# A change to a kernel

A Trainium2 kernel in Tile for eight cores. Each change is traced through the code before it is run; then its result is given, and at the end why.

## The inputs

From the reference program:

~~~python
D_MODEL = 1024
BATCH = 1
SEQ = 256
DEPTH = 2
CTX_LEN = 256
GRID_W = 64
NORM_EPS = 1e-6
N_BRANCHES = 3
GLA_HEADS = 4
GLA_DK = D_MODEL // (2 * GLA_HEADS)
GLA_DV = D_MODEL // GLA_HEADS
GLA_QK = GLA_HEADS * GLA_DK
GLA_V = GLA_HEADS * GLA_DV
GLA_RANK = 16
GLA_TEMP = 16.0
GLA_CHUNK = 64
HEAD_DIM = 128
ATT_Q_HEADS = D_MODEL // HEAD_DIM
ATT_KV_HEADS = ATT_Q_HEADS // 4
ATT_GROUP = ATT_Q_HEADS // ATT_KV_HEADS
ATT_Q = ATT_Q_HEADS * HEAD_DIM
ATT_KV = ATT_KV_HEADS * HEAD_DIM
ROPE_THETA = 10000.0
Q_BLOCK = 128
LRU_WIDTH = D_MODEL
LRU_BLOCKS = 8
LRU_BW = LRU_WIDTH // LRU_BLOCKS
LRU_C = 8.0
LRU_CONV = 4
LRU_CONV_LEFT = 2
D_FF = 2816
FFN_CONV = 3
FFN_CONV_LEFT = 1
IN_SPLITS = (GLA_QK, GLA_QK, GLA_V, GLA_V, GLA_RANK, GLA_RANK,
             ATT_Q, ATT_KV, ATT_KV, LRU_WIDTH, LRU_WIDTH, N_BRANCHES * D_MODEL)
D_IN = 2 * GLA_QK + 2 * GLA_V + 2 * GLA_RANK + ATT_Q + 2 * ATT_KV + 2 * LRU_WIDTH + N_BRANCHES * D_MODEL
~~~

The reference program's inputs, by name, type and shape, before any split over the cores:

~~~text
x: bfloat16 [1, 256, 1024]
c: bfloat16 [1, 1024]
ctx: bfloat16 [1, 256, 1024]
c_ctx: bfloat16 [1024]
w_ada: bfloat16 [2, 1024, 6144]
b_ada: bfloat16 [2, 6144]
norm_gains: bfloat16 [2, 4, 1024]
w_in: bfloat16 [2, 1024, 9760]
gla_w_decay: bfloat16 [2, 2, 16, 512]
gla_b_decay: bfloat16 [2, 2, 512]
gla_norm_g: bfloat16 [2, 1024]
att_q_norm_g: bfloat16 [2, 128]
att_k_norm_g: bfloat16 [2, 128]
lru_conv_w: bfloat16 [2, 4, 1024]
lru_conv_b: bfloat16 [2, 1024]
lru_w_gates: bfloat16 [2, 2, 2, 8, 128, 128]
lru_b_gates: bfloat16 [2, 2, 2, 1024]
lru_lambda: bfloat16 [2, 2, 1024]
w_branch: bfloat16 [2, 3, 1024, 1024]
w_out: bfloat16 [2, 1024, 1024]
ffn_w_up: bfloat16 [2, 1024, 5632]
ffn_conv_w: bfloat16 [2, 3, 5632]
ffn_conv_b: bfloat16 [2, 5632]
ffn_w_down: bfloat16 [2, 2816, 1024]
~~~

## The kernel

This version passes the check below.

~~~python
import math
import ml_dtypes
import numpy as np
import concourse.bass as bass
from concourse import mybir
BF = mybir.dt.bfloat16
F32 = mybir.dt.float32
U8 = mybir.dt.uint8
ALU = mybir.AluOpType
AF = mybir.ActivationFunctionType
ET = mybir.EngineType
AX = mybir.AxisListType
ALL = ("core_a", "core_b", "hbm")
G8 = [list(range(8))]
D = 1024
EPS = 1e-6
MTS = (128, 128, 96)
NF, NB = 13, 14
def input_shard_spec():
    return {
        "w_ada": (None, None, ALL),
        "b_ada": (None, ALL),
        "lru_conv_w": (None, None, ALL),
        "lru_conv_b": (None, ALL),
        "lru_w_gates": (None, None, None, ALL, None, None),
        "lru_b_gates": (None, None, None, ALL),
        "lru_lambda": (None, None, ALL),
        "w_branch": (None, None, None, ALL),
        "gla_w_decay": (None, None, None, ("core_a", "core_b")),
        "gla_b_decay": (None, None, ("core_a", "core_b")),
        "gla_norm_g": (None, ALL),
        "w_out": (None, ALL, None),
        "ffn_w_down": (None, ALL, None),
    }
def _consts():
    bf = ml_dtypes.bfloat16
    ident = np.eye(128, dtype=np.float32).astype(bf)
    d = np.arange(128)
    axis, half, j = d // 64, (d % 64) // 32, d % 32
    n = np.arange(256)
    pos = np.stack([n // 64, n % 64]).astype(np.float32)
    inv = (1.0 / (np.float32(10000.0) ** (np.arange(0, 64, 2, dtype=np.float32) / 64))).astype(np.float32)
    ang = pos[axis] * inv[j][:, None]
    rope = np.concatenate([np.cos(ang), np.sin(ang)], axis=1).astype(bf)
    rot = np.zeros((128, 128), np.float32)
    for i in range(128):
        if half[i] == 0:
            rot[i + 32, i] = -1.0
        else:
            rot[i - 32, i] = 1.0
    s = np.arange(128)[:, None]
    t = np.arange(128)[None, :]
    mf = np.tile((t >= s).astype(np.uint8), (1, 4))
    mb = np.tile((t <= s).astype(np.uint8), (1, 4))
    p = np.arange(128)
    hs = ((p[:, None] // 32 == p[None, :] // 32) & (p[:, None] % 16 == p[None, :] % 16)).astype(np.float32)
    return hs, ident, rope, rot.astype(bf), np.concatenate([mf, mb], axis=1)
def kernel(tc, ins, outs):
    nc = tc.nc
    V, S, P, PE, SP = nc.vector, nc.scalar, nc.gpsimd, nc.tensor, nc.sync
    hs_np, ident_np, rope_np, rot_np, mask_np = _consts()
    d_hs = nc.inline_tensor(hs_np, name="c_hs")
    d_id = nc.inline_tensor(ident_np, name="c_ident")
    d_rope = nc.inline_tensor(rope_np, name="c_rope")
    d_rot = nc.inline_tensor(rot_np, name="c_rot")
    d_mask = nc.inline_tensor(mask_np, name="c_mask")
    pid = SP.partition_id()
    from contextlib import ExitStack
    es = ExitStack()
    with es:
        cst = es.enter_context(tc.sbuf_pool(name="cst", bufs=1))
        wp = es.enter_context(tc.sbuf_pool(name="wp", bufs=1))
        ap_ = es.enter_context(tc.sbuf_pool(name="act", bufs=1))
        tmp = es.enter_context(tc.sbuf_pool(name="tmp", bufs=1))
        sm = es.enter_context(tc.sbuf_pool(name="sm", bufs=3))
        ps = es.enter_context(tc.psum_pool(name="ps", bufs=8))
        def ft(name):
            return tmp.tile([128, 512], F32, name=name, tag="F", bufs=NF)
        def bt(name):
            return tmp.tile([128, 512], BF, name=name, tag="B", bufs=NB)
        def bank(dt=F32, shape=None, name="pst"):
            return ps.tile(shape or [128, 512], dt, name=name, tag="bank")
        wada = {}
        wada[0] = wp.tile([128, 8, 768], BF, name="wada")
        def ada_part(l, h_):
            return wada[l][:, 4 * h_:4 * h_ + 4, :], ins["w_ada"][l, 512 * h_:512 * h_ + 512, :].rearrange("(k p) c -> p k c", p=128)
        o_, i_ = ada_part(0, 0)
        P.dma_start(out=o_, in_=i_)
        xin = bt("xin")
        prow = cst.tile([92, 128], BF, name="prow")
        ident = cst.tile([128, 128], BF, name="ident")
        pida = S.partition_id()
        for t_ in range(2):
            for h_ in range(2):
                for q_, n_, p_, src in ((SP, 0, pid, "x"), (S, 64, pida, "ctx")):
                    xo = q_.snap(128 * t_ + 16 * p_)
                    r_ = n_ + 32 * t_ + 16 * h_
                    q_.dma_start(out=xin[r_:r_ + 16, :], in_=ins[src][0, bass.ds(xo, 16), 512 * h_:512 * h_ + 512])
        P.dma_start(out=ident[:], in_=d_id[:, :])
        hsum = cst.tile([128, 128], F32, name="hsum")
        P.dma_start(out=hsum[:], in_=d_hs[:, :])
        o_, i_ = ada_part(0, 1)
        P.dma_start(out=o_, in_=i_)
        SP.dma_start(out=prow[0:8, :], in_=ins["c"][0, :].rearrange("(k p) -> k p", p=128))
        S.dma_start(out=prow[8:16, :], in_=ins["c_ctx"][:].rearrange("(k p) -> k p", p=128))
        SP.dma_start(out=prow[16:28, :], in_=ins["b_ada"].rearrange("l (i q) -> (l i) q", i=6))
        S.dma_start(out=prow[28:92, :], in_=ins["norm_gains"].rearrange("l g (k p) -> (l g k) p", p=128))
        es.enter_context(tc.manual_schedule(engines={ET.Activation, ET.PE, ET.SP, V.engine}))
        def hold_(t, hold):
            if hold is not None:
                V.tensor_copy(t, hold)
        def load_ada(l, hold=None):
            t = wp.tile([128, 8, 768], BF, name="wada")
            hold_(t[0:1, 0, 0:1], hold)
            wada[l] = t
            for h_ in range(2):
                o_, i_ = ada_part(l, h_)
                SP.dma_start(out=o_, in_=i_)
        offs = {
            "lr": 3072, "lx": 4640 + 128 * pid, "q": 128 * (pid // 2), "k": 512 + 128 * (pid // 2),
            "v0": 1024 + 128 * pid, "v1": 1024 + 128 * (pid + 1 - 2 * (pid % 2)), "av": 4384 + 128 * (pid // 4),
            "aq": 3104 + 128 * pid, "ak": 4128 + 128 * (pid // 4), "ly": 5664 + 128 * pid, "r": 2048 + 128 * pid,
            "g0": 6688 + 128 * pid, "g1": 7712 + 128 * pid, "g2": 8736 + 128 * pid,
        }
        win, wbr, wout, wup, wdn = {}, {}, {}, {}, {}
        snapped = {}
        wlr = [cst.tile([128, 8, 128], BF, name="w_lr%d" % l) for l in range(2)]
        for t in wlr:
            P.memset(t[:, :, 32:128], 0.0)
        def load_seg(l, n_, hold=None):
            w_ = {"lr": 32, "vv": 384}.get(n_, 128)
            t = wlr[l] if n_ == "lr" else wp.tile([128, 8, w_], BF, name="w_" + n_)
            win[l, n_] = t
            hold_(t[0:1, 0, 0:1], hold)
            for j, m_ in enumerate(("v0", "v1", "av") if n_ == "vv" else (n_,)):
                if m_ not in snapped:
                    snapped[m_] = offs[m_] if isinstance(offs[m_], int) else SP.snap(offs[m_])
                cw = min(w_, 128)
                SP.dma_start(
                    out=t[:, :, 128 * j:128 * j + cw],
                    in_=ins["w_in"][l, :, bass.ds(snapped[m_], cw)].rearrange("(k p) c -> p k c", p=128),
                )
        def load_br(l, hold=None):
            t = wp.tile([128, 3, 8, 128], BF, name="wbr")
            wbr[l] = t
            hold_(t[0:1, 2, 0, 0:1], hold)
            for i in (2, 1, 0):
                SP.dma_start(out=t[:, i], in_=ins["w_branch"][l, i].rearrange("(k p) c -> p k c", p=128))
        def load_out(l):
            t = wp.tile([128, D], BF, name="wout")
            wout[l] = t
            SP.dma_start(out=t[:], in_=ins["w_out"][l])
        up_off = SP.snap(352 * pid)
        def load_up(l, hold=None):
            t = wp.tile([128, 8, 2, 352], BF, name="wup")
            wup[l] = t
            hold_(t[0:1, 0, 0, 0:1], hold)
            for gv in range(2):
                SP.dma_start(
                    out=t[:, :, gv, :],
                    in_=ins["ffn_w_up"][l, :, bass.ds(up_off + 2816 * gv, 352)].rearrange("(k p) c -> p k c", p=128),
                )
        def load_dn(l):
            t = wp.tile([128, 3, D], BF, name="wdn")
            wdn[l] = t
            SP.dma_start(out=t[:, 0:2, :], in_=ins["ffn_w_down"][l, 0:256, :].rearrange("(m p) c -> p m c", p=128))
            SP.dma_start(out=t[0:96, 2, :], in_=ins["ffn_w_down"][l, 256:352, :])
        load_seg(0, "lr")
        load_seg(0, "lx")
        lrow = cst.tile([32, 128], BF, name="lrow")
        for r0, r1, src in (
            (0, 8, ins["lru_conv_w"].rearrange("l t p -> (l t) p")),
            (10, 18, ins["lru_b_gates"].rearrange("l d g p -> (l d g) p")),
            (18, 22, ins["lru_lambda"].rearrange("l d p -> (l d) p")),
            (22, 26, ins["gla_b_decay"].rearrange("l d p -> (l d) p")),
            (8, 10, ins["lru_conv_b"][:, :]),
            (26, 28, ins["gla_norm_g"][:, :]),
            (28, 30, ins["att_q_norm_g"][:, :]),
            (30, 32, ins["att_k_norm_g"][:, :]),
        ):
            SP.dma_start(out=lrow[r0:r1, :], in_=src)
        wdec = cst.tile([32, 2, 2, 128], BF, name="wdec")
        V.memset(wdec[:], 0.0)
        for dd in range(2):
            SP.dma_start(out=wdec[16 * dd:16 * dd + 16, :, dd, :], in_=ins["gla_w_decay"][:, dd].rearrange("l r c -> r l c"))
        ones = cst.tile([128, 128], BF, name="ones")
        V.memset(ones[:], 1.0)
        zeros = cst.tile([128, 512], BF, name="zeros")
        V.memset(zeros[:], 0.0)
        atf = cst.tile([128, 512], BF, name="atf")
        atb = cst.tile([128, 512], BF, name="atb")
        V.memset(atf[:], 0.0)
        V.memset(atb[:], 0.0)
        xpad = cst.tile([128, 2, 260], BF, name="xpad")
        V.memset(xpad[:], 0.0)
        epsc = cst.tile([128, 4], F32, name="epsc")
        V.memset(epsc[:, 0:1], EPS)
        V.memset(epsc[:, 1:2], 128.0 * EPS)
        V.memset(epsc[:, 2:3], 1e-18)
        V.memset(epsc[:, 3:4], -math.log(4.0))
        X = cst.tile([128, 512], F32, name="X")
        def allgather(dst, src, pattern, n=16):
            with tc.collective(replica_groups=G8, shared_outs=[dst], sems=1) as c:
                (r,) = c.sems
                c.remote_dma_broadcast_einops(dst, src, remote_sem=r, repeat=pattern)
                c.wait_inc(r, n, acquire=[dst])
        def alltoall(dst, src, pattern, n=16):
            with tc.collective(replica_groups=G8, shared_outs=[dst], sems=1) as c:
                (r,) = c.sems
                c.remote_dma_broadcast_einops(dst, src, remote_sem=r, rearrange=pattern)
                c.wait_inc(r, n, acquire=[dst])
        tset = lambda n_: S.preload_act_table_set(n_)
        SET_A, SET_B, SET_S, SET_C, SET_G = "natural_log_exp_and_others", "exp_and_others", "softplus", "silu_and_others", "gelu_apprx_tanh_and_others"
        def act(out, in_, f, **kw):
            return S.activation(out, in_, f, **kw)
        def row_rstd(ss, n, scale):
            p_ = bank(name="p_hs")
            w_ = ss.shape[-1]
            for j in range(w_):
                PE.matmul(p_[0:n, 0:1], hsum[0:n, 0:n], ss[:, j:j + 1], start=(j == 0), stop=(j == w_ - 1))
            u = sm.tile([128, 1], F32, name="rs_u")
            act(u[0:n, :], p_[0:n, 0:1], AF.Ln, scale=scale, bias=epsc[0:n, 0:1])
            r = sm.tile([128, 1], F32, name="rs_r")
            act(r[0:n, :], u[0:n, :], AF.Exp, scale=-0.5)
            return r[0:n, :]
        def warm(n):
            p_ = bank(name="p_warm")
            for _ in range(n):
                PE.matmul(p_[:], ones[:], zeros[:], start=True, stop=True)
        def exchange(parts):
            with tc.collective(replica_groups=G8, shared_outs=[d_ for d_, _ in parts], sems=len(parts)) as c:
                rs_ = list(c.sems)
                for r_, (d_, s_) in zip(rs_, parts):
                    c.remote_dma_broadcast_einops(d_, s_, remote_sem=r_, repeat="R p f -> S p R f")
                for r_, (d_, s_) in zip(rs_, parts):
                    c.wait_inc(r_, 16, acquire=[d_])
        def norm_send(src, n, extra=None, nwarm=11, w0=6, w1=3, mid=None):
            sq = bt("sq")
            ss = sm.tile([128, 1], F32, name="ss")
            act(sq[0:n, :], src, AF.Square, accum_out=ss[0:n, :])
            if mid is not None:
                mid()
            warm(w0)
            r = row_rstd(ss[0:n, :], n, 1.0 / 1024.0)
            warm(w1)
            xh = bt("xh")
            V.tensor_scalar(xh[0:n, :], src, r, None, ALU.mult)
            pt = bank(BF, [128, 4, 128], name="psT")
            for k in range(4):
                PE.transpose(pt[:, k, 0:n], xh[0:n, 128 * k:128 * k + 128], ident[0:n, 0:n])
            nj = n // 32
            mine = tmp.tile([128, 4 * n], BF, name="hTmine%d" % nj, bufs=1)
            V.tensor_copy(mine[:].rearrange("p (k t) -> p k t", k=4), pt[:, :, 0:n])
            al = ap_.tile([128, 8, 4 * n], BF, name="hTall", tag="hTall")
            parts = [(al[:], mine[:])]
            if extra is not None:
                parts.append(extra())
            exchange(parts)
            warm(nwarm)
            return al[:].rearrange("p r (k j h a) -> p r k j h a", k=4, h=2, a=16), nj
        def modulated(al_nj, A, Sh):
            al, nj = al_nj
            hN = ap_.tile([128, 8, 128 * nj], BF, name="hN", tag="hN")
            for k in range(8):
                for s in range(nj // 2):
                    t_ = 128 * (nj - 2) if s == 0 else 0
                    o = hN[:, k, t_:t_ + 256].rearrange("p (j r a) -> p j r a", j=2, r=8)
                    i_ = al[:, :, k % 4, 2 * s:2 * s + 2, k // 4, :].rearrange("p r j a -> p j r a")
                    if k in (2, 5):
                        act(o, i_, AF.Identity, scale=A[:, k, s:s + 1], bias=Sh[:, k, s:s + 1])
                    else:
                        V.tensor_scalar(o, i_, A[:, k, s:s + 1], Sh[:, k, s:s + 1], ALU.mult, ALU.add)
            return hN
        tset(SET_A)
        warm(14)
        par = cst.tile([128, 92], F32, name="par")
        silc = cst.tile([128, 8, 2], BF, name="silc")
        bada = lambda l: par[:, 16 + 6 * l:22 + 6 * l]
        gain = lambda l, g: par[:, 28 + 32 * l + 8 * g:36 + 32 * l + 8 * g]
        def conditioning():
            p_par = bank(BF, [128, 92], name="p_par")
            PE.transpose(p_par[:], prow[:], ident[0:92, 0:92])
            V.tensor_copy(par[:], p_par[:])
            ec = sm.tile([128, 16], F32, name="ec")
            ncl = sm.tile([128, 16], F32, name="ncl")
            V.tensor_scalar(ncl[:], par[:, 0:16], -1.0, 80.0, ALU.mult, ALU.min)
            act(ec[:], ncl[:], AF.Exp)
            V.tensor_scalar(ec[:], ec[:], 1.0, None, ALU.add)
            V.reciprocal(ec[:], ec[:])
            V.tensor_tensor(silc[:].rearrange("p k s -> p s k"), ec[:].rearrange("p (s k) -> p s k", s=2),
                            par[:, 0:16].rearrange("p (s k) -> p s k", s=2), ALU.mult)
        def mod_part(l):
            p_ = bank(F32, [128, 6, 2], name="psmod")
            mine = sm.tile([128, 6, 2], F32, name="mm", bufs=1)
            for j in range(6):
                for k in range(8):
                    PE.matmul(p_[:, j, :], wada[l][:, k, 128 * j:128 * j + 128], silc[:, k, :], start=(k == 0), stop=(k == 7))
            V.tensor_tensor(mine[:], p_[:], bada(l).unsqueeze(2).broadcast_to([128, 6, 2]), ALU.add)
            m = cst.tile([128, 8, 12], F32, name="mods", bufs=2)
            return m, mine
        def mod_view(m):
            return m[:].rearrange("p r f -> p (r f)").rearrange("p (v k s) -> p v k s", v=6, k=8)
        def scale_vec(m, j, l, g, name):
            A = cst.tile([128, 8, 2], F32, name=name)
            V.scalar_tensor_tensor(A[:], m[:, j], 1.0, gain(l, g).unsqueeze(2).broadcast_to([128, 8, 2]), ALU.add, ALU.mult)
            return A[:]
        def row_prep(m, j, l, g, fac, name):
            bv = sm.tile([128, 8, 2], F32, name="bv")
            V.scalar_tensor_tensor(bv[:], m[:, j], fac, gain(l, g).unsqueeze(2).broadcast_to([128, 8, 2]), ALU.mult, ALU.mult)
            be = tmp.tile([128, 4, 4, 2, 16], BF, name="bexp", bufs=2)
            for j_ in range(4):
                V.tensor_copy(be[:, :, j_], bv[:, :, j_ // 2].rearrange("p (h k) -> p k h", h=2).unsqueeze(3).broadcast_to([128, 4, 2, 16]))
            return be, name
        def row_vec(be, name):
            p_ = bank(name="p_bv")
            for k in range(4):
                PE.matmul(p_[:, 128 * k:128 * k + 128], be[:, k].rearrange("p j h a -> p (j h a)"), ident[:], start=True, stop=True)
            B = cst.tile([128, 512], BF, name=name)
            act(B[:], p_[:], AF.Copy)
            return B
        par_ = {}
        def derived():
            p_lp = bank(BF, [128, 32], name="p_lp")
            PE.transpose(p_lp[:], lrow[:], ident[0:32, 0:32])
            lpar = cst.tile([128, 32], F32, name="lpar")
            V.tensor_copy(lpar[:], p_lp[:])
            hbg = cst.tile([128, 2, 4], F32, name="hbg")
            V.tensor_scalar(hbg[:], lpar[:, 10:18].rearrange("p (l g) -> p l g", l=2), 0.5, None, ALU.mult)
            nbd = cst.tile([128, 2, 2], F32, name="nbd")
            V.tensor_scalar(nbd[:], lpar[:, 22:26].rearrange("p (l d) -> p l d", l=2), -1.0, None, ALU.mult)
            g8 = cst.tile([128, 2, 1], F32, name="g8")
            V.tensor_scalar(g8[:], lpar[:, 26:28].unsqueeze(2), 0.5, None, ALU.mult)
            gkn = cst.tile([128, 2], F32, name="gkn")
            V.tensor_scalar(gkn[:], lpar[:, 30:32], math.sqrt(128.0), None, ALU.mult)
            tset(SET_S)
            coef = cst.tile([128, 2, 2], F32, name="coef")
            ncoef = cst.tile([128, 2, 2], F32, name="ncoef")
            lsp = sm.tile([128, 2, 2], F32, name="lsp")
            act(lsp[:], lpar[:, 18:22].rearrange("p (l d) -> p l d", l=2), AF.Softplus, scale=-1.0)
            V.tensor_scalar(coef[:], lsp[:], -4.0, None, ALU.mult)
            V.tensor_scalar(ncoef[:], lsp[:], 4.0, None, ALU.mult)
            cdiag = cst.tile([128, 2, 4, 128], BF, name="cdiag")
            def make_cdiag(l):
                for k in range(4):
                    V.tensor_scalar(cdiag[:, l, k, :], ident[:], lpar[:, 4 * l + k:4 * l + k + 1], None, ALU.mult)
            make_cdiag(0)
            par_.update(lpar=lpar, hbg=hbg, nbd=nbd, g8=g8, gkn=gkn, coef=coef, ncoef=ncoef, cdiag=cdiag, make_cdiag=make_cdiag)
        def mods0():
            mt_["t"], mine = mod_part(0)
            derived()
            return mt_["t"][:], mine[:].rearrange("p a b -> p (a b)")
        mt_ = {}
        h0 = norm_send(xin[:], 128, mods0, 8, 2, 3, conditioning)
        V.tensor_copy(X[:], xin[:])
        m0t = mt_["t"]
        lpar, hbg, nbd, g8, gkn, coef, ncoef, make_cdiag = (par_[n_] for n_ in ("lpar", "hbg", "nbd", "g8", "gkn", "coef", "ncoef", "make_cdiag"))
        cdiag = par_["cdiag"]
        conv_b = lambda l: lpar[:, 8 + l:9 + l]
        qn_g = lambda l: lpar[:, 28 + l:29 + l]
        m0 = mod_view(m0t)
        A1, S1 = scale_vec(m0, 1, 0, 0, "A1_0"), m0[:, 0]
        late = m0t[0:1, 7, 0:1]
        rot = cst.tile([128, 128], BF, name="rot")
        rope = cst.tile([128, 2, 256], BF, name="rope")
        mask = cst.tile([128, 2, 512], U8, name="mask")
        wg = cst.tile([128, 2, 4, 128], BF, name="wg")
        for n_ in ("aq", "ak", "q", "k", "vv", "ly", "r", "g2", "g1", "g0"):
            load_seg(0, n_, late if n_ == "aq" else None)
            if n_ == "k":
                SP.dma_start(out=rot[:], in_=d_rot[:, :])
                SP.dma_start(out=rope[:], in_=d_rope[:, :].rearrange("p (a b) -> p a b", a=2))
            if n_ == "vv":
                SP.dma_start(out=mask[:], in_=d_mask[:, :].rearrange("p (a b) -> p a b", a=2))
                for l in range(2):
                    SP.dma_start(out=wg[:, l], in_=ins["lru_w_gates"][l, :, :, 0].rearrange("d g i j -> i (d g) j"))
        load_br(0)
        load_out(0)
        frow = cst.tile([8, 2, 352], BF, name="frow")
        fsl = lambda ap: ap.rearrange("r (v c) -> r v c", v=2)[:, :, bass.ds(up_off, 352)]
        SP.dma_start(out=frow[0:6], in_=fsl(ins["ffn_conv_w"].rearrange("l t c -> (l t) c")))
        SP.dma_start(out=frow[6:8], in_=fsl(ins["ffn_conv_b"]))
        load_up(0)
        load_dn(0)
        fpar = cst.tile([128, 6, 8], F32, name="fpar")
        def make_fpar():
            p_f = bank(BF, [128, 6, 8], name="p_f")
            for gv in range(2):
                for m in range(3):
                    w_ = MTS[m]
                    PE.transpose(p_f[0:w_, 3 * gv + m, :], frow[:, gv, 128 * m:128 * m + w_], ident[0:8, 0:8])
            for gv in range(2):
                V.tensor_copy(fpar[:, 3 * gv:3 * gv + 2, :], p_f[:, 3 * gv:3 * gv + 2, :])
                V.tensor_copy(fpar[0:96, 3 * gv + 2, :], p_f[0:96, 3 * gv + 2, :])
        rows = {}
        prep = {}
        def mods_prep(l, m):
            prep[l] = (row_prep(m, 2, l, 1, 0.5, "B1_%d" % l), scale_vec(m, 4, l, 2, "A2_%d" % l), m[:, 3], row_prep(m, 5, l, 3, 1.0, "B2_%d" % l))
        def mods_rest(l):
            b1, a2, s2, b2 = prep[l]
            rows[l] = (row_vec(*b1), a2, s2, row_vec(*b2))
        hin = h0
        pend = ["lr", "lx", "aq", "ak", "q", "k", "vv", "ly", "r", "g2", "g1", "g0"]
        def next_segs(l, n, hold):
            if l == 0:
                for i in range(n):
                    load_seg(1, pend.pop(0), hold if i == 0 else None)
        for l in range(2):
            last = l == 1
            t0 = 256 if last else 0
            nt = 512 - t0
            hN = modulated(hin, A1, S1)
            if l == 1:
                load_br(1, hN[0:1, 7, 0:1])
                load_out(1)
                load_up(1)
                load_dn(1)
            def lhs_tok(k, i):
                return hN[:, k, 128 * i:128 * i + 128]
            def proj(*names, need=False):
                f0 = t0 if need else 0
                ps_ = [bank(name="pj_" + n_) for n_ in names]
                for k in range(8):
                    for n_, p_ in zip(names, ps_):
                        PE.matmul(p_[:, f0:], win[l, n_][:, k, :], hN[:, k, f0:], start=(k == 0), stop=(k == 7))
                return ps_ if len(names) > 1 else ps_[0]
            def bk(name):
                return tmp.tile([128, 512], BF, name=name, bufs=1)
            p_lr, p_lx = proj("lr", "lx")
            lr = bt("lr")[0:32, :]
            V.tensor_copy(lr, p_lr[0:32, :])
            act(xpad[:, :, 2:258], p_lx[:].rearrange("p (s t) -> p s t", s=2), AF.Copy)
            p_aq = proj("aq", need=True)
            sps = []
            for dd in range(2):
                p_z = bank(name="pz%d" % dd)
                PE.matmul(p_z[:], wdec[:, l, dd, :], lr, start=True, stop=True)
                sp_ = ft("sp%d" % dd)
                act(sp_[:], p_z[:], AF.Softplus, scale=-1.0, bias=nbd[:, l, dd:dd + 1])
                sps.append(sp_)
            tset(SET_A)
            c0t = ft("cumf")
            V.tensor_tensor_scan(c0t[:], sps[0][:], zeros[:], 0.0, ALU.add, ALU.add)
            c1t = tmp.tile([128, 513], F32, name="cumb", bufs=1)
            V.memset(c1t[:, 0:1], 0.0)
            V.tensor_tensor_scan(c1t[:, 1:513], sps[1][:], zeros[:], 0.0, ALU.add, ALU.add)
            if l == 0:
                mods_prep(0, m0)
            p_ak = proj("ak")
            qk = {}
            def qk_sq(nm, p_, f0):
                sq = bt("asq")
                act(sq[:, f0:], p_[:, f0:], AF.Square)
                p_s = bank(name="p_ss")
                PE.matmul(p_s[:, f0:], ones[:], sq[:, f0:], start=True, stop=True)
                return p_s
            def qk_norm(nm, p_, p_s, gap, f0):
                ln = ft("aln")
                act(ln[:, f0:], p_s[:, f0:], AF.Ln, bias=epsc[:, 1:2])
                rr = ft("arr")
                act(rr[:, f0:], ln[:, f0:], AF.Exp, scale=-0.5)
                qk[nm] = xn = bk("xn" + nm)
                V.scalar_tensor_tensor(xn[:, f0:], p_[:, f0:], gap, rr[:, f0:], ALU.mult, ALU.mult)
            def midsub(dst, src, mids):
                V.tensor_tensor(dst[:].rearrange("p (n t) -> p n t", n=4), src.rearrange("p (n t) -> p n t", n=4), mids, ALU.subtract)
            df = ft("df")
            db = ft("db")
            mids_f = c0t[:].rearrange("p (n t) -> p n t", n=4)[:, :, 63:64]
            mids_b = c1t[:, 0:512].rearrange("p (n t) -> p n t", n=4)[:, :, 64:65]
            midsub(df, c0t[:], mids_f.broadcast_to([128, 4, 128]))
            midsub(db, c1t[:, 0:512], mids_b.broadcast_to([128, 4, 128]))
            dec = sm.tile([128, 6], F32, name="dec")
            mf_ = c0t[:].rearrange("p (n t) -> p n t", n=4)[:, :, 63]
            mb_ = c1t[:, 0:512].rearrange("p (n t) -> p n t", n=4)[:, :, 64]
            P.tensor_tensor(dec[:, 0:3], mf_[:, 1:4], mf_[:, 0:3], ALU.subtract)
            P.tensor_tensor(dec[:, 3:4], mb_[:, 1:2], mb_[:, 0:1], ALU.subtract)
            P.tensor_tensor(dec[:, 4:5], c1t[:, 512:513], mb_[:, 3:4], ALU.subtract)
            P.tensor_tensor(dec[:, 4:5], dec[:, 4:5], mb_[:, 0:1], ALU.add)
            P.tensor_tensor(dec[:, 5:6], mb_[:, 3:4], mb_[:, 2:3], ALU.subtract)
            p_q = proj("q", need=True)
            ps_q = qk_sq("q", p_aq, t0)
            ps_k = qk_sq("k", p_ak, 0)
            p_k = proj("k")
            qk_norm("q", p_aq, ps_q, qn_g(l), t0)
            qk_norm("k", p_ak, ps_k, gkn[:, l:l + 1], 0)
            E = {}
            for dd, src, sg in ((0, df, -1.0), (1, db, 1.0)):
                ek = ft("ek%d" % dd)
                act(ek[:], src[:], AF.Exp, scale=-sg / 16.0)
                eq = ft("eq%d" % dd)
                act(eq[:, t0:], src[:, t0:], AF.Exp, scale=sg / 16.0)
                E[dd] = (eq, ek)
            dece = sm.tile([128, 6], F32, name="dece")
            act(dece[:], dec[:], AF.Exp, scale=-1.0 / 16.0)
            qd, ki = [], []
            def decayed(dd):
                k_ = bt("ki%d" % dd)
                V.tensor_tensor(k_[:], p_k[:], E[dd][1][:], ALU.mult)
                q_ = bk("qd%d" % dd)
                V.scalar_tensor_tensor(q_[:, t0:], p_q[:, t0:], 128.0 ** -0.5, E[dd][0][:, t0:], ALU.mult, ALU.mult)
                qd.append(q_)
                ki.append(k_)
            vt = tmp.tile([128, 4, 384], BF, name="vt", bufs=1)
            def v_tile(i):
                p_v = bank(name="p_v")
                for k in range(8):
                    PE.matmul(p_v[:, 0:384], lhs_tok(k, i), win[l, "vv"][:, k, :], start=(k == 0), stop=(k == 7))
                act(vt[:, i, :], p_v[:, 0:384], AF.Copy)
            p_xc = bank(name="p_xc")
            for k in range(4):
                PE.matmul(p_xc[:].rearrange("p (s t) -> p s t", s=2), cdiag[:, l, k, :], xpad[:, :, k:k + 256], start=(k == 0), stop=(k == 3))
            xc = bk("xc")
            act(xc[:], p_xc[:], AF.Identity, bias=conv_b(l))
            tset(SET_B)
            tg = {}
            def lru_gates(dd):
                for g in range(2):
                    p_g = bank(name="p_gate")
                    PE.matmul(p_g[:], wg[:, l, 2 * dd + g, :], xc[:], start=True, stop=True)
                    t = (ft if g == 0 else bt)("tg%d%d" % (dd, g))
                    act(t[:], p_g[:], AF.Tanh, scale=0.5, bias=hbg[:, l, 2 * dd + g:2 * dd + g + 1])
                    tg[dd, g] = t
            la, lt = {}, {}
            def lru_coef(dd, part=None):
                if part != 1:
                    lt[dd] = ft("lt%d" % dd)
                    act(lt[dd][:], tg[dd, 0][:], AF.Tanh, scale=ncoef[:, l, dd:dd + 1], bias=ncoef[:, l, dd:dd + 1])
                if part != 0:
                    la[dd] = ft("la%d" % dd)
                    act(la[dd][:], tg[dd, 0][:], AF.Exp, scale=coef[:, l, dd:dd + 1], bias=coef[:, l, dd:dd + 1])
            gxs, m2s = {}, {}
            def lru_m2(dd):
                gxs[dd] = gx = bt("gx%d" % dd)
                V.scalar_tensor_tensor(gx[:], tg[dd, 1][:], 1.0, xc[:], ALU.add, ALU.mult)
                a2 = ft("a2")
                V.tensor_tensor(a2[:], la[dd][:], la[dd][:], ALU.mult)
                m2s[dd] = m2 = ft("m2%d" % dd)
                V.scalar_tensor_tensor(m2[:], a2[:], 1.0, lt[dd][:], ALU.add, ALU.mult)
            decayed(0)
            decayed(1)
            v_tile(0)
            lru_gates(0)
            rp = {}
            for nm in "qk":
                p_rot = bank(name="p_rot")
                PE.matmul(p_rot[:, 0:256], rot[:], qk[nm][:, 256:512], start=True, stop=True)
                t1 = bt("rp1")[:, 0:256]
                V.tensor_tensor(t1, qk[nm][:, 256:512], rope[:, 0, :], ALU.mult)
                rp[nm] = (p_rot, t1)
            for nm in "qk":
                p_rot, t1 = rp[nm]
                t2 = bt("rp2")[:, 0:256]
                V.tensor_tensor(t2, p_rot[:, 0:256], rope[:, 1, :], ALU.mult)
                V.tensor_tensor(qk[nm][:, 256:512], t1, t2, ALU.add)
            v_tile(1)
            lru_gates(1)
            lru_coef(0)
            n0 = t0 // 128
            v_tile(2)
            PT = ap_.tile([128, 4, 512], BF, name="PT", tag="shD")
            scs = {}
            tiles = range(3, n0 - 1, -1)
            for i in tiles:
                nk = 256 if i < 2 else 512
                p_s = bank(name="p_sc")
                PE.matmul(p_s[:, 0:nk], qk["q"][:, 128 * i:128 * i + 128], qk["k"][:, 0:nk], start=True, stop=True)
                nm_ = sm.tile([128, 1], F32, name="nmax", bufs=4)
                V.tensor_reduce(nm_[:], p_s[:, 0:nk], op=ALU.max, axis=AX.X, negate=True)
                pr = bt("prob")
                sm_ = sm.tile([128, 1], F32, name="ssum", bufs=4)
                act(pr[:, 0:nk], p_s[:, 0:nk], AF.Exp, bias=nm_[:], accum_out=sm_[:])
                scs[i] = (nk, pr, sm_)
            p_as = []
            for dd in range(2):
                p_a = bank(name="p_att")
                for n in range(n0, 4):
                    sl = slice(128 * n, 128 * n + 128)
                    PE.matmul(p_a[:, sl], ki[dd][:, sl], qd[dd][:, sl], start=True, stop=True)
                p_as.append(p_a)
            p_kt = bank(BF, [128, 6, 128], name="p_kt")
            order = [(0, 0), (0, 1), (0, 2), (1, 1), (1, 0), (1, 3)]
            for j, (dd, n) in enumerate(order):
                PE.transpose(p_kt[:, j, :], ki[dd][:, 128 * n:128 * n + 128], ident[:])
            kt_ = tmp.tile([128, 6, 128], BF, name="kt_", bufs=1)
            V.tensor_copy(kt_[:], p_kt[:])
            for dd, at in ((0, atf), (1, atb)):
                V.copy_predicated(at[:, t0:], mask[:, dd, t0:], p_as[dd][:, t0:])
            v_tile(3)
            p_y = proj("ly", need=True)
            lru_coef(1, part=0)
            y2 = ft("y2")
            act(y2[:, t0:], p_y[:, t0:], AF.Square)
            lru_coef(1, part=1)
            pns = {}
            for i in tiles:
                nk, pr, sm_ = scs[i]
                ri = sm.tile([128, 1], F32, name="rinv")
                V.reciprocal(ri[:], sm_[:])
                pns[i] = pn = bt("probn")
                V.tensor_scalar(pn[:, 0:nk], pr[:, 0:nk], ri[:], None, ALU.mult)
            T = {}
            prev = {}
            def state(st):
                p_u = bank(name="p_u")
                for dd in range(2):
                    j = 3 * dd + st
                    o = p_u[:, 256 * dd:256 * dd + 256]
                    PE.matmul(o, kt_[:, j, :], vt[:, order[j][1], 0:256], start=True, stop=(st == 0))
                    if st > 0:
                        PE.matmul(o, ident[:], prev[dd][:], start=False, stop=True)
                for dd in range(2):
                    j = 3 * dd + st
                    nxt = [(1, 2, 3), (0, 3, 2)][dd][st]
                    tb = tmp.tile([128, 256], BF, name="T%d%d" % (dd, nxt), bufs=1)
                    V.tensor_scalar(tb[:], p_u[:, 256 * dd:256 * dd + 256], dece[:, j:j + 1], None, ALU.mult)
                    prev[dd] = tb
                    T[dd, nxt] = tb
            state(0)
            V.scalar_tensor_tensor(y2[:, t0:], y2[:, t0:], 1.0 / 0.044715, p_y[:, t0:], ALU.add, ALU.mult)
            ty = bt("ty")
            act(ty[:, t0:], y2[:, t0:], AF.Tanh, scale=0.044715 * math.sqrt(2.0 / math.pi))
            p_r = proj("r", need=True)
            rt = bt("rt")
            act(rt[:, t0:], p_r[:, t0:], AF.Tanh, scale=0.5)
            rs = bk("rs")
            tset(SET_A)
            lru_m2(0)
            for i in tiles:
                nk = scs[i][0]
                p_t = bank(BF, [128, 4, 128], name="p_pt")
                for kt in range(nk // 128):
                    PE.transpose(p_t[:, kt, :], pns[i][:, 128 * kt:128 * kt + 128], ident[:])
                V.tensor_copy(PT[:, 0:nk // 128, 128 * i:128 * i + 128], p_t[:, 0:nk // 128, :])
            state(1)
            lru_m2(1)
            gy = bk("gy")
            V.scalar_tensor_tensor(gy[:, t0:], ty[:, t0:], 1.0, p_y[:, t0:], ALU.add, ALU.mult)
            V.scalar_tensor_tensor(rs[:, t0:], rt[:, t0:], 1.0, p_r[:, t0:], ALU.add, ALU.mult)
            tgs, pgs = {}, {}
            def gate_proj(i):
                pgs[i] = proj("g%d" % i, need=True)
            def gate_act(i):
                t = bk("tgm%d" % i)
                act(t[:, t0:], pgs[i][:, t0:], AF.Tanh, scale=0.5)
                tgs[i] = t
            gate_proj(2)
            state(2)
            srs = []
            def lru_root(dd):
                lm = ft("lm")
                act(lm[:], m2s[dd][:], AF.Ln, bias=epsc[:, 2:3])
                sr = bt("sr%d" % dd)
                act(sr[:], lm[:], AF.Exp, scale=0.5, bias=epsc[:, 3:4])
                srs.append(sr)
            lru_root(0)
            lru_root(1)
            p_ov = [bank(name="p_ov0"), bank(name="p_ov1")]
            for hf_ in range(2):
                vs = slice(128 * hf_, 128 * hf_ + 128)
                for n in range(n0, 4):
                    sl = slice(128 * n, 128 * n + 128)
                    parts = [(vt[:, n, vs], atf[:, sl]), (vt[:, n, vs], atb[:, sl])]
                    for dd in range(2):
                        if (dd, n) in T:
                            parts.append((T[dd, n][:, vs], qd[dd][:, sl]))
                    for j, (a_, b_) in enumerate(parts):
                        PE.matmul(p_ov[hf_][:, sl], a_, b_, start=(j == 0), stop=(j == len(parts) - 1))
            p_o = bank(name="p_ao")
            for kt in range(4):
                PE.matmul(p_o[:, 256:512], vt[:, kt, 256:384], PT[:, kt, 256:512], start=(kt == 0), stop=(kt == 3))
            if not last:
                for kt in range(2):
                    PE.matmul(p_o[:, 0:256], vt[:, kt, 256:384], PT[:, kt, 0:256], start=(kt == 0), stop=(kt == 1))
            p_s = bank(name="p_gss")
            for hf_ in range(2):
                sq = bt("asq")
                act(sq[:, t0:], p_ov[hf_][:, t0:], AF.Square)
                PE.matmul(p_s[:, t0:], ones[:], sq[:, t0:], start=(hf_ == 0), stop=(hf_ == 1))
            ln = ft("aln")
            act(ln[:, t0:], p_s[:, t0:], AF.Ln, scale=1.0 / 256.0, bias=epsc[:, 0:1])
            rr = ft("arr")
            act(rr[:, t0:], ln[:, t0:], AF.Exp, scale=-0.5)
            brA = ap_.tile([128, 512], BF, name="br1")
            act(brA[:, t0:], p_o[:, t0:], AF.Copy)
            on = bt("on")
            brG = ap_.tile([128, 512], BF, name="br0")
            def gla_out():
                V.scalar_tensor_tensor(on[:, t0:], p_ov[0][:, t0:], g8[:, l, :], rr[:, t0:], ALU.mult, ALU.mult)
                V.tensor_tensor(brG[:, t0:], on[:, t0:], rs[:, t0:], ALU.mult)
            hs = []
            for dd in range(2):
                u = bt("u")
                V.tensor_tensor(u[:], srs[dd][:], gxs[dd][:], ALU.mult)
                h = bt("hs%d" % dd)
                if dd == 0:
                    V.tensor_tensor_scan(h[:], la[dd][:], u[:], 0.0, ALU.mult, ALU.add)
                else:
                    hf = ft("hsf")[:, 0:256]
                    V.tensor_tensor_scan(hf[:, ::-1], la[dd][:, 0:256][:, ::-1], u[:, 0:256][:, ::-1], 0.0, ALU.mult, ALU.add)
                    if not last:
                        V.tensor_copy(h[:, 0:256], hf)
                    V.tensor_tensor_scan(h[:, 256:512][:, ::-1], la[dd][:, 256:512][:, ::-1], u[:, 256:512][:, ::-1], hf[:, 0:1], ALU.mult, ALU.add)
                hs.append(h)
            V.tensor_tensor(hs[0][:, t0:], hs[0][:, t0:], hs[1][:, t0:], ALU.add)
            brL = ap_.tile([128, 512], BF, name="br2")
            V.tensor_tensor(brL[:, t0:], hs[0][:, t0:], gy[:, t0:], ALU.mult)
            gla_out()
            halves = [(256, 512)] + ([] if last else [(0, 256)])
            allb, p_bs = {}, {}
            for i in range(3):
                allb[i] = ap_.tile([128, 8, nt], BF, name="ball%d" % i, tag=("shA", "shB", "shC")[i])
            def merge_mm(i, c_=None):
                if i not in p_bs:
                    p_bs[i] = bank(name="p_b%d" % i)
                f_, e_ = c_ or (t0, 512)
                for k in range(8):
                    PE.matmul(p_bs[i][:, f_:e_], wbr[l][:, i, k, :], allb[i][:, k, f_ - t0:e_ - t0], start=(k == 0), stop=(k == 7))
            gate_proj(1)
            gate_proj(0)
            tset(SET_B)
            for i in (2, 1, 0):
                gate_act(i)
            tset(SET_A)
            br = {0: brG, 1: brA, 2: brL}
            seq = (1, 2, 0)
            ex = [(allb[i][:], br[i][:, t0:]) for i in seq[:2]]
            ex += [(allb[seq[2]][:, :, f_ - t0:e_ - t0], br[seq[2]][:, f_:e_]) for f_, e_ in halves]
            exchange(ex)
            merge_mm(seq[0])
            merge_mm(seq[1])
            for h_ in halves:
                merge_mm(seq[2], h_)
            acc = None
            ntile = nt // 128
            nr = 32 * ntile
            mixd = bt("mixd")
            for n_, i in enumerate(seq):
                p_b = p_bs[i]
                t = ft("mx%d" % i)
                for c_ in ([slice(t0, 512)] if n_ < 2 else [slice(f_, e_) for f_, e_ in halves]):
                    V.scalar_tensor_tensor(t[:, c_], tgs[i][:, c_], 1.0, p_b[:, c_], ALU.add, ALU.mult)
                    if n_ > 0:
                        o_ = acc if n_ == 1 else mixd
                        V.tensor_tensor(o_[:, c_], acc[:, c_], t[:, c_], ALU.add)
                if n_ == 0:
                    acc = t
            def reduce_scatter(parts, npre, window, nwin=11):
                ysd = ap_.tile([128, 2 * ntile, 512], BF, name="ysd", tag="shA")
                yrc = ap_.tile([128, 8, 512], BF, name="yrc", tag="shB")
                todo = []
                for q_ in range(2 * ntile):
                    i_ = (q_ // 2 + 2) % 4
                    todo.append([None, parts(i_, q_ % 2)])
                def mms(q_, a_, b_):
                    if todo[q_][0] is None:
                        todo[q_][0] = bank(name="p_rs")
                    pr_ = todo[q_][1]
                    for n_ in range(a_, min(b_, len(pr_))):
                        PE.matmul(todo[q_][0][:], pr_[n_][0], pr_[n_][1], start=(n_ == 0), stop=(n_ == len(pr_) - 1))
                for q_ in range(npre):
                    mms(q_, 0, 2)
                for q_ in range(2 * ntile):
                    mms(q_, 2 if q_ < npre else 0, 3)
                    if q_ % 2 == 0:
                        act(ysd[:, q_, :], todo[q_][0][:], AF.Copy)
                    else:
                        V.tensor_copy(ysd[:, q_, :], todo[q_][0][:])
                hr = nr // 2
                cuts = [(yrc[hr * u_:hr * u_ + hr, :, :], ysd[:, ntile * u_:ntile * u_ + ntile, :]) for u_ in range(2)]
                with tc.collective(replica_groups=G8, shared_outs=[d_ for d_, _ in cuts], sems=2) as c:
                    rs_ = list(c.sems)
                    for r_, (d_, s_) in zip(rs_, cuts):
                        c.remote_dma_broadcast_einops(d_, s_, remote_sem=r_, rearrange="R (S a) q c -> S (q a) R c")
                    for r_, (d_, s_) in zip(rs_, cuts):
                        c.wait_inc(r_, 16, acquire=[d_])
                window()
                warm(nwin)
                py = [bank(name="p_y0"), bank(name="p_y1")]
                for u_ in range(2):
                    for r_ in range(8):
                        PE.matmul(py[u_][0:nr, 0:256], ident[0:nr, 0:nr], yrc[0:nr, r_, 256 * u_:256 * u_ + 256], start=(r_ == 0), stop=(r_ == 7))
                return [p_[0:nr, 0:256] for p_ in py], yrc[0:1, 0, 0:1]
            def post(py, B, scale, dst):
                ss = sm.tile([128, 2], F32, name="ss2")
                junk = bt("junk")
                t = ft("yb")
                cs = [slice(0, 256), slice(256, 512)]
                for u_ in range(2):
                    act(junk[0:nr, cs[u_]], py[u_], AF.Square, accum_out=ss[0:nr, u_:u_ + 1])
                for u_ in (1, 0):
                    V.tensor_tensor(t[0:nr, cs[u_]], py[u_], B[0:nr, cs[u_]], ALU.mult)
                warm(2)
                r = row_rstd(ss[0:nr, :], nr, scale)
                V.scalar_tensor_tensor(dst, t[0:nr, :], r, X[0:nr, :], ALU.mult, ALU.add)
            def mix_window():
                if l == 0:
                    mods_rest(0)
                    make_fpar()
            py, got = reduce_scatter(lambda i_, h_: [(mixd[:, 128 * i_:128 * i_ + 128], wout[l][:, 512 * h_:512 * h_ + 512])], 0, mix_window)
            if l == 0:
                load_ada(1, got)
            next_segs(l, 3, None)
            B1, A2, S2, B2 = rows[l]
            post(py, B1, 1.0 / 4096.0, X[0:nr, :])
            def mods1():
                mt_["t"], mine = mod_part(1)
                return mt_["t"][:], mine[:].rearrange("p a b -> p (a b)")
            h2 = norm_send(X[0:nr, :], nr, mods1 if l == 0 else None)
            tset(SET_C)
            hF = modulated(h2, A2, S2)
            next_segs(l, 7, hF[0:1, 0, 0:1])
            sg = nt // 256
            if l == 0:
                m1 = mod_view(mt_["t"])
                A1, S1 = scale_vec(m1, 1, 1, 0, "A1_1"), m1[:, 0]
                mods_prep(1, m1)
                make_cdiag(1)
            actT = tmp.tile([128, 3, 512], BF, name="actT")
            seg = lambda ap: ap.rearrange("p (s t) -> p s t", s=sg)
            for m in range(3):
                mw = MTS[m]
                pu = [bank(name="p_up0"), bank(name="p_up1")]
                for k, gv in ([(k, gv) for k in range(8) for gv in range(2)] if m == 0 else [(k, gv) for gv in range(2) for k in range(8)]):
                        PE.matmul(pu[gv][0:mw, 0:nt], wup[l][:, k, gv, 128 * m:128 * m + mw], hF[:, k, :], start=(k == 0), stop=(k == 7))
                cv = []
                for gv in range(2):
                    fp = lambda j: fpar[0:mw, 3 * gv + m, j:j + 1]
                    c_ = ft("cv%d" % gv)
                    act(c_[0:mw, 0:nt], pu[gv][0:mw, 0:nt], AF.Identity, scale=fp(3 * l + 1), bias=fp(6 + l))
                    cs, us = seg(c_[0:mw, 0:nt]), seg(pu[gv][0:mw, 0:nt])
                    V.scalar_tensor_tensor(cs[:, :, 1:256], us[:, :, 0:255], fp(3 * l), cs[:, :, 1:256], ALU.mult, ALU.add)
                    V.scalar_tensor_tensor(cs[:, :, 0:255], us[:, :, 1:256], fp(3 * l + 2), cs[:, :, 0:255], ALU.mult, ALU.add)
                    cv.append(c_)
                sg_t = bt("silg")
                act(sg_t[0:mw, 0:nt], cv[0][0:mw, 0:nt], AF.Silu)
                V.tensor_tensor(actT[0:mw, m, t0:512], cv[1][0:mw, 0:nt], sg_t[0:mw, 0:nt], ALU.mult)
            tset(SET_A)
            def ffn_window():
                if l == 0:
                    mods_rest(1)
            py, got = reduce_scatter(lambda i_, h_: [
                (actT[0:MTS[m], m, 128 * i_:128 * i_ + 128], wdn[l][0:MTS[m], m, 512 * h_:512 * h_ + 512]) for m in range(3)],
                6 if l == 0 else 4, ffn_window)
            next_segs(l, 2, got)
            if l == 0:
                post(py, B2, 1.0 / 1024.0, X[:])
                hin = norm_send(X[:], 128, nwarm=15)
                tset(SET_S)
            else:
                ob = bt("ob")
                post(py, B2, 1.0 / 1024.0, ob[0:64, :])
        oall = ap_.tile([64, 8, 512], BF, name="oall", tag="shC")
        allgather(oall[:], ob[0:64, :], "R p f -> S p R f")
        ov = outs[0][0].rearrange("(j r a) (h c) -> j h a r c", j=2, r=8, h=2)
        for j in range(2):
            for h_ in range(2):
                q_ = 32 * j + 16 * h_
                (SP if h_ else S).dma_start(out=ov[j, h_], in_=oall[q_:q_ + 16, :, :])
~~~

## The check

Each version is built for the chip and then run in the instruction-level simulator with its race detector on. The run must end, and the outputs must be finite and agree with the reference within bounds. A version can fail by a data race, a semaphore race, a deadlock, NaN or inf, wrong values, a read of memory that it has not written, or a refusal by the build. The simulator fills memory that was never written with NaN and refuses most reads of bytes that still belong to an earlier tile. Tile gives a tile its slot at its first write; tiles of one tag take their slots in the order in which the code first writes them, while other ready work may be reordered; a deadlock over slots is found when the kernel is built.

## Change 1, to the kernel above

~~~diff
--- before.py
+++ after.py
@@ -528,11 +528,13 @@
                     la[dd] = ft("la%d" % dd)
                     act(la[dd][:], tg[dd, 0][:], AF.Exp, scale=coef[:, l, dd:dd + 1], bias=coef[:, l, dd:dd + 1])
             gxs, m2s = {}, {}
+            def lru_pre(dd):
+                gxs[dd] = gx = bk("gx%d" % dd)
+                P.scalar_tensor_tensor(gx[:], tg[dd, 1][:], 1.0, xc[:], ALU.add, ALU.mult)
+                m2s[dd] = a2 = ft("a2%d" % dd)
+                P.tensor_tensor(a2[:], la[dd][:], la[dd][:], ALU.mult)
             def lru_m2(dd):
-                gxs[dd] = gx = bt("gx%d" % dd)
-                V.scalar_tensor_tensor(gx[:], tg[dd, 1][:], 1.0, xc[:], ALU.add, ALU.mult)
-                a2 = ft("a2")
-                V.tensor_tensor(a2[:], la[dd][:], la[dd][:], ALU.mult)
+                a2 = m2s[dd]
                 m2s[dd] = m2 = ft("m2%d" % dd)
                 V.scalar_tensor_tensor(m2[:], a2[:], 1.0, lt[dd][:], ALU.add, ALU.mult)
             decayed(0)
@@ -554,6 +556,7 @@
             v_tile(1)
             lru_gates(1)
             lru_coef(0)
+            lru_pre(0)
             n0 = t0 // 128
             v_tile(2)
             PT = ap_.tile([128, 4, 512], BF, name="PT", tag="shD")
@@ -590,6 +593,7 @@
             y2 = ft("y2")
             act(y2[:, t0:], p_y[:, t0:], AF.Square)
             lru_coef(1, part=1)
+            lru_pre(1)
             pns = {}
             for i in tiles:
                 nk, pr, sm_ = scs[i]
@@ -632,18 +636,20 @@
                 V.tensor_copy(PT[:, 0:nk // 128, 128 * i:128 * i + 128], p_t[:, 0:nk // 128, :])
             state(1)
             lru_m2(1)
+            pgs = {}
+            def gate_proj(i):
+                pgs[i] = proj("g%d" % i, need=True)
+            gate_proj(2)
+            state(2)
             gy = bk("gy")
             V.scalar_tensor_tensor(gy[:, t0:], ty[:, t0:], 1.0, p_y[:, t0:], ALU.add, ALU.mult)
             V.scalar_tensor_tensor(rs[:, t0:], rt[:, t0:], 1.0, p_r[:, t0:], ALU.add, ALU.mult)
-            tgs, pgs = {}, {}
-            def gate_proj(i):
-                pgs[i] = proj("g%d" % i, need=True)
+            tgs = {}
             def gate_act(i):
                 t = bk("tgm%d" % i)
                 act(t[:, t0:], pgs[i][:, t0:], AF.Tanh, scale=0.5)
                 tgs[i] = t
-            gate_proj(2)
-            state(2)
+            gate_proj(1)
             srs = []
             def lru_root(dd):
                 lm = ft("lm")
@@ -714,7 +720,6 @@
                 f_, e_ = c_ or (t0, 512)
                 for k in range(8):
                     PE.matmul(p_bs[i][:, f_:e_], wbr[l][:, i, k, :], allb[i][:, k, f_ - t0:e_ - t0], start=(k == 0), stop=(k == 7))
-            gate_proj(1)
             gate_proj(0)
             tset(SET_B)
             for i in (2, 1, 0):
~~~

### Trace

1. Hunks in order.
 - H1: new `lru_pre(dd)`. Its product `gx` becomes a `bk` tile (own tags gx0 and gx1, one buffer, [128,512] bf16) instead of a tag "B" tile, written by `P.scalar_tensor_tensor`. `la*la` goes to `ft("a2%d")` on tag "F" by `P.tensor_tensor`. `lru_m2` picks the square up from `m2s[dd]`.
 - H2: `lru_pre(0)` after `lru_coef(0)`.
 - H3: `lru_pre(1)` after `lru_coef(1, part=1)`.
 - H4: `gate_proj(2)` and `state(2)` move ahead of the `gy` and `rs` products; `gate_proj(1)` moves ahead of `lru_root`. PSUM tag "bank", 8 slots.
 - H5: the old `gate_proj(1)` is removed.

2. H1, names. `m2s[dd] = a2` is set in `lru_pre`; `lru_m2` reads `a2 = m2s[dd]` before rebinding it to `m2`. So `lru_root` still reads `m2s[dd][:]` as the product with `lt`. `gxs[dd]` is read only in `V.tensor_tensor(u[:], srs[dd][:], gxs[dd][:], ALU.mult)`, and both keys are filled by then. In H4 `pgs` is created before `gate_proj(2)` and `tgs` before `gate_act`; no earlier read of either exists.

3. H1, operands on GpSimd. `tg[dd,1]` is a `bt` tile, `xc` a `bk` tile, `la` and `a2` `ft` tiles, `gx` a `bk` tile: all SBUF, all starting at partition 0 with 128 partitions. The Trainium skill's GPSIMD page denies that engine PSUM, and no PSUM operand is here. Elementwise `tensor_tensor` is described for it, and the kernel already uses it for `dec`. For a scalar-tensor-tensor form on GpSimd the Trainium skill does not say; `P.scalar_tensor_tensor` has no other use in the file. This remains a small risk for H. The output is bf16 from an fp32 computation with no accumulation.

4. H2 and H3, who writes the inputs. `lru_pre(0)` follows `lru_gates(0)`, which writes tg00 and tg01, and `lru_coef(0)`, whose default `part=None` takes both branches and writes lt0 and la0. `lru_pre(1)` follows `lru_gates(1)` and both parts of `lru_coef(1, ...)`. `xc` comes before every gate. All of these writes precede under the same names.
 Could the GpSimd work race, since GpSimd is missing from `manual_schedule(engines={ET.Activation, ET.PE, ET.SP, V.engine})`? These are plain accesses to pool tiles. Tile records the RAW on `la` and on `tg[dd,1]`, the RAW from `a2` into the V product, and the WAR on gx0 from layer 0's `u` to layer 1's write, and it places the semaphores. Each Q7 core touches its own 16 partitions, and the two new instructions do not read each other's output. No race.

5. H1, space. Two new 1024-byte tiles; sum per partition in bytes, with small tiles rounded to 32.
 - cst: 26720 (the largest: wlr 4096, four B rows 4096, X, cdiag and wg 2048 each).
 - wp: wada 12288 + ten segments 20480 + vv 6144 + wbr 6144 + wout 2048 + wup 11264 + wdn 6144 = 64512.
 - act: hTall, hN, shA, shB, shC 40960 + PT 4096 + br 3072 = 48128.
 - tmp before: F 13·2048 = 26624, B 14·1024 = 14336, hTmine 1536, bexp 2048, cumb 2080, ten `bk` tiles 10240, vt 3072, kt_ 1536, six T tiles 3072, actT 3072 = 67616. After: 69664.
 - sm: about 1664.
 Total 210688. The SBUF page of the Trainium skill gives 224 KiB less 16 KiB of descriptor scratch, about 208 KiB. About 2,100 remain. It fits, narrowly.

6. H2/H3, tag "F" with 13 slots. First writes in layer 0 from the gates up to hsf: tg00, tg10, lt0, la0, a20, lt1, y2, la1, a21, m20, m21, lm, lm, aln, arr, hsf. The earlier F tiles (sp, cumf, df, db, ln, rr, ek, eq) finish by `decayed` and the `dec` reads. tg00 ends with la0, tg10 with la1. Live at a21: lt0, la0, a20, lt1, y2, la1, a21 = 7; with m20, 8. a20 and lt0 end at m20. Even counting m21 on top the total is 9, below 13.
 Could a20 on the unscheduled engine block lt1 on Activation? a20 needs only la0, written earlier on Activation, plus gx0's inputs, also earlier. No cycle. The tag gains no tiles in total, since `lru_m2` used to take two a2 tiles as well.

7. H1, tag "B" with 14 slots. gx0 and gx1 leave it and tg01, tg11 are released earlier. Demand only falls.

8. H4, bank order in layer 0 (t0 = 0, four tiles): p_y, p_u(0), p_r, four p_pt, p_u(1), p_g2, p_u(2), now p_g1, then p_ov0, p_ov1, p_ao, p_gss, p_g0.
 V now runs: PT copies, state(1) scalings, m2(1), state(2) scalings, then `gy` and `rs`. So p_y and p_r stay live until V passes state(2). Suspicion: p_g2 is the eighth bank after p_y; if slots were handed out cyclically, p_g2 would wait for `gy`, `gy` would sit behind state(2)'s V work, and that needs p_u(2), behind p_g2 on PE. A cycle.

9. Test of step 8's assumption. Tile allocates from a pool of free slots. The earlier code shows it too: on tag "B" the writes after tg01 are four rope tiles, tg11, four `prob`, four `probn`, then `ty`, the 14th. With cyclic slots `ty` would need tg01's slot, which the old code released only at gx0, itself a "B" tile first written after `ty`. That would have been a cycle in a version that passes. So slots are not cyclic.
 Count live banks instead. At p_g2: p_y, p_r, plus p_pt and p_u(1), which drain on V without needing p_g2. At p_u(2): p_y, p_r, p_g2, p_u(2) = 4 persistent. At p_g1: at most 5. Then V frees p_u(2), p_y and p_r with nothing from PE beyond them. The `lru_m2` ops ahead of them on V need only la, lt and a2.

10. H4, later banks. p_g2, p_g1, p_ov0, p_ov1, p_ao, p_gss = 6, with p_g0 7. Both p_gss and p_ao are read on Activation before the `gate_act` calls, and p_ov by `gla_out` on V and by Activation squares. The first merge bank is the eighth, and the `gate_act` reads do not depend on merges. In H5 the state before `tset(SET_B)` is as before: all three gate banks written. Layer 1 has two p_pt fewer, so less pressure.

11. H4, inputs of the moved matmuls. `gate_proj(1)` reads `win[l, "g1"]`, loaded ahead of layer 0's use, and in layer 1 by the last `next_segs(l, 2, got)` (12 segments as 3 + 7 + 2). `hN` is still live. `state(2)` reads `kt_`, `vt` and `prev`, all written before; `dece` columns 2 and 5 too. `gy` and `rs` are read much later, by `brL` and `gla_out`. Values are unchanged: same operands, same formula, and V order still puts both products before those reads.

12. Weighing. No ordering or value fault found. Riskiest new access: p_g2 and p_u(2) being claimed while p_y and p_r await V; the free-slot count of step 9 closes it. Residual doubts: GpSimd accepting the scalar-tensor-tensor form, and the SBUF total with about 2.1 KB to spare. Forecast: the version passes.

Verdict before the run: it passes the check (chance of passing: 83 in 100).

### Result

The version was refused by the build.

~~~text
ValueError: I-588: Engine Pool is invalid for TensorScalarPtr instruction. Must be DVE. A scalar_tensor_tensor runs only on the Vector engine (DVE), and the compiler refuses the program. Use nc.vector.scalar_tensor_tensor
~~~

## Trying a fix

Message I-588 says that engine Pool is invalid for a TensorScalarPtr instruction and that a scalar_tensor_tensor runs only on the Vector engine. The line that the change adds is "P.scalar_tensor_tensor(gx[:], tg[dd, 1][:], 1.0, xc[:], ALU.add, ALU.mult)" in lru_pre, with P bound to nc.gpsimd. Step 3 named this form as a doubt, and the verdict let it pass. The call at lru_pre(0) already traces it in layer 0. In this form, as a scalar_tensor_tensor, the product has to be issued on V, as it was before the change. The repair swaps only the engine, so the early place and the own gx0 and gx1 buffers stay, and the square of la stays on Pool as a plain tensor_tensor. Every other scalar_tensor_tensor in the kernel is already on V.

~~~diff
--- before.py
+++ after.py
@@ -531,5 +531,5 @@
             def lru_pre(dd):
                 gxs[dd] = gx = bk("gx%d" % dd)
-                P.scalar_tensor_tensor(gx[:], tg[dd, 1][:], 1.0, xc[:], ALU.add, ALU.mult)
+                V.scalar_tensor_tensor(gx[:], tg[dd, 1][:], 1.0, xc[:], ALU.add, ALU.mult)
                 m2s[dd] = a2 = ft("a2%d" % dd)
                 P.tensor_tensor(a2[:], la[dd][:], la[dd][:], ALU.mult)
~~~

The refused form is gone, and the operands and the rounding are those of the original product. V now reaches it earlier, but tg01, tg11 and xc are written before both calls and need nothing behind them on V, so no cycle arises. The tile counts of the change are untouched: about 210688 of about 212,800 bytes, and the banks drain through V. What remains is a fault that the early refusal hid, in space, slots or the Pool squares. Chance of passing: 86 in 100.

The patched version passed the check.

The run confirms that the refusal is gone and that the build, slots and values hold with both products on V; the patched version was not run on a chip. The patch cures the fault for the check and adds no wait for its own sake. It gives up the Pool placement of `gx` and keeps the earlier call, the own buffers and the Pool squares. No other printed line needs mending.

## Why change 1 failed

The deciding rule comes from the message: whether an engine may run an instruction is a matter of the instruction itself, and legal operands, shapes and ordering do not make up for it. Before the change the prefix of `V.scalar_tensor_tensor(...)` protected the product. The square is another instruction, `P.tensor_tensor(a2[:], ...)`, and it stands unchanged on Pool in the patched version.

On a chip. The build refuses this version, so no program exists and nothing reaches a chip.

The trace in hindsight. Step 3 went wrong. It checked memory and partitions, but left the legality of the instruction on Pool open as "a small risk for H"; the `tensor_tensor` that it named beside it is a different instruction. Step 12 repeats the doubt and still forecasts a pass. The printed code gave a warning: every other `scalar_tensor_tensor` is on `V`, while the only Pool arithmetic in the passing kernel is the `P.tensor_tensor` group on `dec`. That does not prove the rule, but it should have weighed more than a small doubt; the rule itself had to be known.

Steps 4 and 9 hold: Tile orders the accesses to the shared tiles, and the new bank order built and passed in the patched version.

To carry over. When an edit moves an instruction from `V` to `P`, check that this very instruction is allowed on Pool, apart from its operands: by the message, `scalar_tensor_tensor` runs only on the Vector engine.
